# A change to a kernel

A Trainium2 kernel in raw Bass for eight cores. Each change is traced through the code before it is run; then its result is given, and at the end why.

## The reference

~~~python
import math
import jax, jax.numpy as jnp
from jax import lax
import numpy as np
D_MODEL = 1024
BATCH = 8
SEQ = 4096
DEPTH = 2
N_HEADS = 8
HEAD_DIM = 64
V_DIM = 2 * HEAD_DIM
ATTN_WIDTH = N_HEADS * 2 * HEAD_DIM
C_CONV = D_MODEL
CONV_K = 31
D_FF = 256 * ((8 * D_MODEL // 3 + 255) // 256)
Q_BLOCK = 128
EPS = 1e-6
IN_COLS = 2 * C_CONV + 3 * ATTN_WIDTH + 2 * D_MODEL
SPLIT_POINTS = [2 * C_CONV,
                2 * C_CONV + ATTN_WIDTH,
                2 * C_CONV + 2 * ATTN_WIDTH,
                2 * C_CONV + 3 * ATTN_WIDTH,
                2 * C_CONV + 3 * ATTN_WIDTH + D_MODEL]
kernel_name = "hybrid_conformer_conv_diff_attn_macaron"
def rms_norm(x, g):
    xf = x.astype(jnp.float32)
    y = xf * lax.rsqrt(jnp.mean(xf * xf, axis=-1, keepdims=True) + EPS)
    return (y * g.astype(jnp.float32)).astype(x.dtype)
def layer_norm(x, g, b):
    xf = x.astype(jnp.float32)
    mu = jnp.mean(xf, axis=-1, keepdims=True)
    xc = xf - mu
    var = jnp.mean(xc * xc, axis=-1, keepdims=True)
    y = xc * lax.rsqrt(var + EPS) * g.astype(jnp.float32) + b.astype(jnp.float32)
    return y.astype(x.dtype)
def swiglu_ffn(h, w_in, w_out):
    a, b = jnp.split(h @ w_in, 2, axis=-1)
    return (jax.nn.silu(a) * b) @ w_out
def conv_module(u_pre, dw, dw_b, ln_g, ln_b, w_out):
    a, gte = jnp.split(u_pre, 2, axis=-1)
    u = a * jax.nn.sigmoid(gte)
    y = lax.conv_general_dilated(
        u, dw[:, None, :].astype(u.dtype), window_strides=(1,),
        padding=[(CONV_K - 1, 0)], dimension_numbers=("NWC", "WIO", "NWC"),
        feature_group_count=u.shape[-1]) + dw_b
    y = jax.nn.silu(layer_norm(y, ln_g, ln_b))
    return y @ w_out
def diff_attention(q, k, v, q_norm, k_norm, lam_q, lam_k, subln, w_o, lambda_init):
    B, T, _ = q.shape
    q = q.reshape(B, T, N_HEADS, 2, HEAD_DIM)
    k = k.reshape(B, T, N_HEADS, 2, HEAD_DIM)
    v = v.reshape(B, T, N_HEADS, V_DIM)
    q = rms_norm(q, q_norm) * (HEAD_DIM ** -0.5)
    k = rms_norm(k, k_norm)
    lq = lam_q.astype(jnp.float32)
    lk = lam_k.astype(jnp.float32)
    lam = (jnp.exp(jnp.sum(lq[0] * lk[0])) - jnp.exp(jnp.sum(lq[1] * lk[1]))
           + lambda_init)
    outs = []
    for i in range(T // Q_BLOCK):
        start = i * Q_BLOCK
        L = start + Q_BLOCK
        qb = q[:, start:L]
        kb = k[:, :L]
        vb = v[:, :L]
        s = jnp.einsum("bqhcd,bkhcd->bhcqk", qb, kb).astype(jnp.float32)
        q_pos = start + jnp.arange(Q_BLOCK)[:, None]
        k_pos = jnp.arange(L)[None, :]
        s = jnp.where(k_pos <= q_pos, s, -jnp.inf)
        p = jax.nn.softmax(s, axis=-1)
        w = p[:, :, 0] - lam * p[:, :, 1]
        outs.append(jnp.einsum("bhqk,bkhe->bqhe", w.astype(vb.dtype), vb))
    o = jnp.concatenate(outs, axis=1)
    o = rms_norm(o, subln) * (1.0 - lambda_init)
    return o.reshape(B, T, ATTN_WIDTH) @ w_o
def setup_inputs(seed: int = 0) -> dict:
    key = jax.random.key(seed)
    ks = jax.random.split(key, 24)
    f32 = jnp.float32
    def w(k, shape, fan_in):
        return jax.random.normal(k, shape, f32) * (fan_in ** -0.5)
    def gain(k, shape):
        return 1.0 + 0.02 * jax.random.normal(k, shape, f32)
    def bias(k, shape):
        return 0.02 * jax.random.normal(k, shape, f32)
    return {
        "x": jax.random.normal(ks[0], (BATCH, SEQ, D_MODEL), f32),
        "ffn1_norm": gain(ks[1], (DEPTH, D_MODEL)),
        "ffn1_w_in": w(ks[2], (DEPTH, D_MODEL, 2 * D_FF), D_MODEL),
        "ffn1_w_out": w(ks[3], (DEPTH, D_FF, D_MODEL), D_FF),
        "mix_norm": gain(ks[4], (DEPTH, D_MODEL)),
        "w_in": w(ks[5], (DEPTH, D_MODEL, IN_COLS), D_MODEL),
        "conv_dw": w(ks[6], (DEPTH, CONV_K, C_CONV), CONV_K),
        "conv_dw_b": bias(ks[7], (DEPTH, C_CONV)),
        "conv_ln_g": gain(ks[8], (DEPTH, C_CONV)),
        "conv_ln_b": bias(ks[9], (DEPTH, C_CONV)),
        "conv_w_out": w(ks[10], (DEPTH, C_CONV, D_MODEL), C_CONV),
        "q_norm": gain(ks[11], (DEPTH, HEAD_DIM)),
        "k_norm": gain(ks[12], (DEPTH, HEAD_DIM)),
        "lam_q": 0.1 * jax.random.normal(ks[13], (DEPTH, 2, HEAD_DIM), f32),
        "lam_k": 0.1 * jax.random.normal(ks[14], (DEPTH, 2, HEAD_DIM), f32),
        "attn_subln": gain(ks[15], (DEPTH, V_DIM)),
        "attn_w_out": w(ks[16], (DEPTH, ATTN_WIDTH, D_MODEL), ATTN_WIDTH),
        "w_out": w(ks[17], (DEPTH, D_MODEL, D_MODEL), D_MODEL),
        "ffn2_norm": gain(ks[18], (DEPTH, D_MODEL)),
        "ffn2_w_in": w(ks[19], (DEPTH, D_MODEL, 2 * D_FF), D_MODEL),
        "ffn2_w_out": w(ks[20], (DEPTH, D_FF, D_MODEL), D_FF),
    }
def reference(x, ffn1_norm, ffn1_w_in, ffn1_w_out, mix_norm, w_in, conv_dw, conv_dw_b,
              conv_ln_g, conv_ln_b, conv_w_out, q_norm, k_norm, lam_q, lam_k,
              attn_subln, attn_w_out, w_out, ffn2_norm, ffn2_w_in, ffn2_w_out):
    for l in range(DEPTH):
        lambda_init = 0.8 - 0.6 * math.exp(-0.3 * l)
        x = x + 0.5 * swiglu_ffn(rms_norm(x, ffn1_norm[l]), ffn1_w_in[l], ffn1_w_out[l])
        h = rms_norm(x, mix_norm[l])
        proj = h @ w_in[l]
        u_pre, q, k, v, g_conv, g_attn = jnp.split(proj, SPLIT_POINTS, axis=-1)
        y_conv = conv_module(u_pre, conv_dw[l], conv_dw_b[l], conv_ln_g[l], conv_ln_b[l],
                             conv_w_out[l])
        y_attn = diff_attention(q, k, v, q_norm[l], k_norm[l], lam_q[l], lam_k[l],
                                attn_subln[l], attn_w_out[l], lambda_init)
        merged = jax.nn.sigmoid(g_conv) * y_conv + jax.nn.sigmoid(g_attn) * y_attn
        x = x + merged @ w_out[l]
        x = x + 0.5 * swiglu_ffn(rms_norm(x, ffn2_norm[l]), ffn2_w_in[l], ffn2_w_out[l])
    return x
~~~

## The kernel

This version passes the check below. Parts that the changes do not touch are left out, as marked.

~~~python
import numpy as np
from contextlib import ExitStack
import concourse.bass as bass
import concourse.mybir as mybir
from concourse.bass_utils import run_bass_kernel_spmd
F32 = mybir.dt.float32
BF16 = mybir.dt.bfloat16
AF = mybir.ActivationFunctionType
ALU = mybir.AluOpType
D = 1024
KC = 8
DFF = 2816
MC = 22
T = 512
NH = 8
CK = 31
HALO = CK - 1
EPS = 1e-6
IN_COLS = 7168
N_CORES = 8
NSLOT = 9
SLOT_W = 2048
NPT = 6
NKV = 4
PAIRS_FROM = 99
C_F1 = 0
C_MIX = 8
C_F2 = 16
C_DW = 24
C_DWB = C_DW + 8 * CK
C_LNG = C_DWB + 8
C_LNB = C_LNG + 8
C_QN = C_LNB + 8
C_KN = C_QN + 1
C_SUB = C_KN + 1
C_LQ = C_SUB + 1
C_LK = C_LQ + 128
NCV = C_LK + 128
class Buf:
    __slots__ = ("name", "w", "r")
    def __init__(self, name):
        self.name = name
        self.w = None
        self.r = {}
class DSem:
    __slots__ = ("sem", "count", "last")
    def __init__(self, sem):
        self.sem = sem
        self.count = 0
        self.last = None
class Op:
    __slots__ = ("eng", "fn", "deps", "sig", "sem", "val", "dsem", "ndma")
class Prog:
    ENGS = ("pe", "act", "dve", "pool", "sp")
    def __init__(self):
        self.ops = {e: [] for e in self.ENGS}
        self.dsems = []
    def add(self, eng, fn, reads=(), writes=(), dsem=None, ndma=1):
        op = Op()
        op.eng = eng
        op.fn = fn
        op.dsem = dsem
        op.ndma = ndma
        op.sig = dsem is not None
        op.sem = None
        op.val = 0
        deps = set()
        for b in reads:
            if b.w is not None:
                deps.add(b.w)
        for b in writes:
            if b.w is not None:
                deps.add(b.w)
            for o in b.r.values():
                deps.add(o)
        if dsem is not None and dsem.last is not None:
            deps.add(dsem.last)
        if eng == "pe":
            deps = {d for d in deps if not (d.eng == "pe" and d.dsem is None)}
        op.deps = list(deps)
        for d in op.deps:
            d.sig = True
        rkey = eng if dsem is None else ("dma", id(op))
        for b in reads:
            b.r[rkey] = op
        for b in writes:
            b.w = op
            b.r = {}
        if dsem is not None:
            dsem.last = op
        self.ops[eng].append(op)
        return op
    def emit(self, nc, block, esem):
        for e in self.ENGS:
            cnt = 0
            for op in self.ops[e]:
# ... lines 97 to 100 left out
                elif op.sig:
                    cnt += 1
                    op.sem = esem[e]
                    op.val = cnt
        def run(engine, e, final=None):
            known = {}
            for op in self.ops[e]:
                need = {}
                for d in op.deps:
                    k = id(d.sem)
                    if k not in need or need[k][1] < d.val:
                        need[k] = (d.sem, d.val)
                for k, (sem, val) in need.items():
                    if known.get(k, 0) < val:
                        engine.wait_ge(sem, val)
                        known[k] = val
                res = op.fn(engine)
                if op.dsem is not None:
                    if not isinstance(res, (list, tuple)):
                        res = [res]
                    assert len(res) == op.ndma
                    for ins in res:
                        ins.then_inc(op.dsem.sem, 16)
                elif op.sig:
                    res.then_inc(op.sem, 1)
            if final is not None:
                final(engine)
        def final_sp(engine):
            for ds in self.dsems:
                if ds.count > 0:
                    engine.wait_ge(ds.sem, ds.count)
        @block.tensor
        def _(eng):
            run(eng, "pe")
        @block.scalar
        def _(eng):
            run(eng, "act")
        @block.vector
        def _(eng):
            run(eng, "dve")
        @block.gpsimd
        def _(eng):
            run(eng, "pool")
        @block.sync
        def _(eng):
            run(eng, "sp", final_sp)
def chunk_table():
    out = []
    def cols(name, col, n):
        for c in range(col, col + n, 256):
            out.append((name, c, 256, 0, KC))
    def ffn(w_in, w_out):
        for g in range(MC // 2):
            cols(w_in, 256 * g, 256)
            cols(w_in, DFF + 256 * g, 256)
        for d in range(KC):
            for half in range(2):
                out.append((w_out, 128 * d, 128, 11 * half, 11))
# ... lines 159 to 168 left out
CHUNKS = chunk_table()
CHUNK_ID = {(c[0], c[1], c[3]): k for k, c in enumerate(CHUNKS)}
NCHUNK = len(CHUNKS)
CHUNK_W = [c[2] * c[4] for c in CHUNKS]
CHUNK_O = [sum(CHUNK_W[:k]) for k in range(NCHUNK)]
WTOT = sum(CHUNK_W)
def build_nc(S, depth, dbg=None):
    NT = S // T
    nc = bass.Bass("TRN2", target_bir_lowering=False)
    xT_in = nc.dram_tensor("xT", [D, S], F32, kind="ExternalInput").ap()
    cvec_in = nc.dram_tensor("cvec", [128, depth * NCV], F32, kind="ExternalInput").ap()
    tri_in = nc.dram_tensor("tri", [128, 256], F32, kind="ExternalInput").ap()
    w32 = nc.dram_tensor("w32", [depth, 128, WTOT], F32, kind="ExternalInput").ap()
    w16 = nc.dram_tensor("w16", [depth, 128, WTOT], BF16, kind="Internal").ap()
    yT_out = nc.dram_tensor("yT", [D, S], F32, kind="ExternalOutput").ap()
    xmid = [nc.dram_tensor(f"xmid{l}", [D, S], F32, kind="Internal").ap() for l in range(max(depth - 1, 1))]
    xs = [nc.dram_tensor(f"xs{l}", [D, S], F32, kind="Internal").ap() for l in range(depth)]
    kvs = [nc.dram_tensor(f"kvs{l}", [NH, NT, 128, 2 * T], BF16, kind="Internal").ap() for l in range(depth)]
    P = Prog()
    es = ExitStack()
    bufs = []
    def B(name):
        b = Buf(name)
        bufs.append(b)
        return b
    class Rot:
        def __init__(self, n):
            self.n = n
            self.i = 0
        def next(self):
            k = self.i % self.n
            self.i += 1
            return k
    with es:
        def sb(name, shape, dt):
            return es.enter_context(nc.sbuf_tensor(name, shape, dt))
        def mksem(name):
            return es.enter_context(nc.semaphore(name))
        def dsem(name):
            d = DSem(mksem(name))
            P.dsems.append(d)
            return d
# ... lines 211 to 220 left out
        UW = T + 32
# ... lines 222 to 224 left out
        y_all = sb("y_all", [128, KC, T], F32)
        y_b = [B(f"y{c}") for c in range(KC)]
# ... lines 227 to 233 left out
        rl2 = sb("rl", [128, 2, T], F32)
        rl = [rl2[:, c, :] for c in range(2)]
        rl_b = [B(f"rl{i}") for i in range(2)]
        ob = [sb(f"ob{i}", [128, T], F32) for i in range(2)]
        ob_b = [B(f"ob{i}") for i in range(2)]
        NKN = 4
# ... lines 240 to 249 left out
        NTMP = 6
        tmp = [sb(f"tmp{i}", [128, T], F32) for i in range(NTMP)]
        tmp_b = [B(f"tmp{i}") for i in range(NTMP)]
        NSQ = 3
        sqb = [sb(f"sqb{i}", [128, T], BF16) for i in range(NSQ)]
        sqb_b = [B(f"sqb{i}") for i in range(NSQ)]
        NTB = 3
# ... lines 257 to 279 left out
        const_b = B("consts")
        epsc = sb("epsc", [128, 1], F32)
# ... lines 282 to 287 left out
        psl = es.enter_context(nc.psum_tensor("psm", [128, T], F32))
        psm = es.enter_context(nc.psum_tensor("psl", [128, T], F32))
        pss = [es.enter_context(nc.psum_tensor(f"pss{i}", [128, 2, T], F32)) for i in range(2)]
        pso = es.enter_context(nc.psum_tensor("pso", [128, 2, T], F32))
        ps = [psl[:], psm[:], pss[0][:, 0, :], pss[0][:, 1, :], pss[1][:, 0, :], pss[1][:, 1, :], pso[:, 0, :], pso[:, 1, :]]
        ps_b = [B(f"ps{i}") for i in range(8)]
        MB = 0
        LB = 1
        OB = [6, 7]
        DENSE = [2, 3, 4, 5, 6, 7]
        cast_ds = [dsem(f"cast_ds{i}") for i in range(4)]
        wst_ds = [dsem(f"wst_ds{i}") for i in range(2)]
        def program(order):
# ... lines 301 to 324 left out
            def cvcol(l, col, n=1):
                return cv[:, l * NCV + col: l * NCV + col + n]
# ... lines 327 to 331 left out
            def cast_weights(l, ks, after=()):
                for k in ks:
                    cols = slice(CHUNK_O[k], CHUNK_O[k] + CHUNK_W[k])
                    P.add("pool", lambda e, cols=cols: e.dma_start(out=w16[l, :, cols], in_=w32[l, :, cols]),
                          reads=list(after), writes=[w16_b[l][k]], dsem=cast_ds[cast_rot.next()])
# ... lines 337 to 354 left out
            def wnext(l, name, col, row=0):
                k = CHUNK_ID[(name, col, row)]
                n = len(asked)
                asked.append((l, k))
                nn, rows = CHUNKS[k][2], CHUNKS[k][4]
                sl = held.pop(n) if order is not None else 0
                if stored.pop(n, False):
                    w = CHUNK_W[k]
                    cols = slice(CHUNK_O[k], CHUNK_O[k] + w)
                    P.add("sp", lambda e: e.dma_start(out=w16[l, :, cols], in_=wslot[sl][:, 0:w]),
                          reads=[wslot_b[sl]], writes=[w16_b[l][k]], dsem=wst_ds[wst_rot.next()])
                return wslot[sl][:, 0:nn * rows].rearrange("p (a b) -> p a b", a=rows), wslot_b[sl], sl
            def wdone(*ws):
                for w in ws:
                    load_into(w[2])
            def mm(out, lhsT, rhs, start, stop, reads, writes):
                P.add("pe", lambda e: e.matmul(out, lhsT=lhsT, rhs=rhs, start=start, stop=stop), reads=reads, writes=writes)
            def act(out, in_, func, reads, writes, **kw):
                P.add("act", lambda e: e.activation(out=out, in_=in_, func=func, **kw), reads=reads, writes=writes)
            def stt(out, in0, scalar, in1, op0, op1, reads, writes):
                P.add("dve", lambda e: e.scalar_tensor_tensor(out=out, in0=in0, scalar=scalar, in1=in1, op0=op0, op1=op1),
                      reads=reads, writes=writes)
            def tt(out, in0, in1, op, reads, writes):
                P.add("dve", lambda e: e.tensor_tensor(out=out, in0=in0, in1=in1, op=op), reads=reads, writes=writes)
            def rstd_from_mean(ms, ms_buf):
                k = tmp_rot.next()
                act(tmp[k][:], ms, AF.Ln, [ms_buf, const_b], [tmp_b[k]], bias=epsc[:, 0:1], scale=1.0)
                act(tmp[k][:], tmp[k][:], AF.Exp, [tmp_b[k]], [tmp_b[k]], scale=-0.5)
                return k
            class Norm:
                def __init__(self, xi, bank):
                    self.xi = xi
                    self.bank = bank
                    self.pending = []
                def feed(self, c, lag=2):
                    x, x_b = xbuf[self.xi], xbuf_b[self.xi]
                    k = sq_rot.next()
                    act(sqb[k][:], x[:, c, :], AF.Square, [x_b[c]], [sqb_b[k]])
                    self.pending.append((k, c))
                    self.drain(lag)
                def drain(self, lag):
                    while len(self.pending) > lag:
                        k, c = self.pending.pop(0)
                        mm(ps[self.bank][:], ones_d[:], sqb[k][:], c == 0, c == KC - 1, [sqb_b[k], const_b], [ps_b[self.bank]])
                def steps(self, l, gcol, hi):
                    self.drain(0)
                    x, x_b = xbuf[self.xi], xbuf_b[self.xi]
                    kr = rstd_from_mean(ps[self.bank][:], ps_b[self.bank])
                    for c in range(KC):
                        stt(hbuf[hi][:, c, :], x[:, c, :], cvcol(l, gcol + c), tmp[kr][:], ALU.mult, ALU.mult,
                            [x_b[c], tmp_b[kr], cv_b], [hbuf_b[hi][c]])
                        yield
                def finish(self, l, gcol, hi):
                    run(self.steps(l, gcol, hi))
            is_open = [False]
            ahead = ["a"]
            def chain(bank, lhs, rhs, n, reads, wbuf):
                for c in range(n):
                    mm(ps[bank][:], lhs(c), rhs(c), c == 0, c == n - 1, [wbuf, reads[c]], [ps_b[bank]])
                    is_open[0] = c < n - 1
                    if c < n - 1:
                        yield
            def run(gen):
                for _ in gen:
                    pass
            def ffn_gen(l, which, hi, xi, bank, tanh, post=None, hook=None, middle=None):
                h, h_b = hbuf[hi], hbuf_b[hi]
                x, x_b = xbuf[xi], xbuf_b[xi]
                for g in range(MC // 2):
                    wa = wnext(l, which + "_w_in", 256 * g)
                    wb = wnext(l, which + "_w_in", DFF + 256 * g)
                    for mi in range(2):
                        m = 2 * g + mi
                        cs = slice(128 * mi, 128 * (mi + 1))
                        ba = bank()
                        yield from chain(ba, lambda c: wa[0][:, c, cs], lambda c: h[:, c, :], KC, h_b, wa[1])
                        k = tmp_rot.next()
                        if tanh:
                            act(tmp[k][:], ps[ba][:], AF.Tanh, [ps_b[ba]], [tmp_b[k]], scale=0.5)
                            stt(tmp[k][:], tmp[k][:], 1.0, ps[ba][:], ALU.add, ALU.mult, [tmp_b[k], ps_b[ba]], [tmp_b[k]])
                        else:
                            act(tmp[k][:], ps[ba][:], AF.Silu, [ps_b[ba]], [tmp_b[k]])
                        ahead[0] = "b"
                        yield
                        bb = bank()
                        yield from chain(bb, lambda c: wb[0][:, c, cs], lambda c: h[:, c, :], KC, h_b, wb[1])
                        tt(hid[:, m, :], ps[bb][:], tmp[k][:], ALU.mult, [ps_b[bb], tmp_b[k]], [hid_b[m]])
                        if mi == 1:
                            wdone(wa, wb)
                        if hook is not None:
                            hook(m)
                        ahead[0] = "a" if m + 1 < MC else "o"
                        yield
                if middle is not None:
                    yield from middle()
                for d in range(KC):
                    w2 = [wnext(l, which + "_w_out", 128 * d, 11 * half) for half in range(2)]
                    bk = bank()
                    for m in range(MC):
                        wd = w2[m // 11]
                        mm(ps[bk][:], wd[0][:, m % 11, :], hid[:, m, :], m == 0, m == MC - 1, [wd[1], hid_b[m]], [ps_b[bk]])
                        is_open[0] = m < MC - 1
                        if m < MC - 1:
                            yield
                    wdone(*w2)
                    stt(x[:, d, :], ps[bk][:], 0.25 if tanh else 0.5, x[:, d, :], ALU.mult, ALU.add,
                        [ps_b[bk], x_b[d]], [x_b[d]])
                    if post is not None:
                        post(d)
                    yield
            def dense_bank():
                return DENSE[dense_rot.next()]
            seq = [(l, i) for l in range(depth) for i in range(NT)]
            def x_move(n, c, b, ext, to_ext, bufs_c):
                v = ext.rearrange("(c p) t -> p c t", p=128)[:, c, seq[n][1] * T:(seq[n][1] + 1) * T]
                s_ = xbuf[b][:, c, :]
                P.add("sp", lambda e: e.dma_start(out=v if to_ext else s_, in_=s_ if to_ext else v),
                      reads=[xbuf_b[b][c]] if to_ext else bufs_c, writes=bufs_c if to_ext else [xbuf_b[b][c]], dsem=x_ds[b][c])
            def x_load(n, c):
                l, i = seq[n]
                x_move(n, c, 0, xT_in if l == 0 else xmid[l - 1], False, [xm_b[l - 1][i][c]] if l > 0 else [])
            def x_spill(n, c):
                l, i = seq[n]
                x_move(n, c, 0, xs[l], True, [xs_b[l][i][c]])
            def x_back(n, c):
                l, i = seq[n]
                x_move(n, c, 1, xs[l], False, [xs_b[l][i][c]])
            def x_store(n, c):
                l, i = seq[n]
                x_move(n, c, 1, yT_out if l == depth - 1 else xmid[l], True, [xm_b[l][i][c]])
            def layer_setup(l):
                lam_init = 0.8 - 0.6 * float(np.exp(-0.3 * l))
                P.add("dve", lambda e: e.tensor_single_scalar(out=lay[:, l * 8 + 0:l * 8 + 1], in_=cvcol(l, C_QN), scalar=0.125, op=ALU.mult),
                      reads=[cv_b], writes=[lay_b])
                P.add("dve", lambda e: e.tensor_single_scalar(out=lay[:, l * 8 + 1:l * 8 + 2], in_=cvcol(l, C_SUB), scalar=1.0 - lam_init, op=ALU.mult),
                      reads=[cv_b], writes=[lay_b])
                tt(lamt[:], cvcol(l, C_LQ, 128), cvcol(l, C_LK, 128), ALU.mult, [cv_b], [lamt_b])
                P.add("dve", lambda e: e.reduce_sum(out=lam2[:, 0:2], in_=lamt[:].rearrange("p (a b) -> p a b", a=2),
                                                    axis=mybir.AxisListType.X),
                      reads=[lamt_b], writes=[lam2_b])
                act(lam2[:, 2:4], lam2[:, 0:2], AF.Exp, [lam2_b], [lam2_b])
                stt(lay[:, l * 8 + 2:l * 8 + 3], lam2[:, 3:4], -lam_init, lam2[:, 2:3], ALU.add, ALU.subtract, [lam2_b], [lay_b])
            def conv_gen(l):
                for c0 in range(0, KC, 2):
                    for k in range(CK):
                        for c in (c0, c0 + 1):
                            if k == 0:
                                P.add("dve", lambda e, c=c: e.tensor_scalar(out=y_all[:, c, :], in0=u_all[:, c, 0:T],
                                                                           scalar1=cvcol(l, C_DW + c * CK), scalar2=cvcol(l, C_DWB + c),
                                                                           op0=ALU.mult, op1=ALU.add),
                                      reads=[u_b[c], cv_b], writes=[y_b[c]])
                            else:
                                stt(y_all[:, c, :], u_all[:, c, k:k + T], cvcol(l, C_DW + c * CK + k), y_all[:, c, :],
                                    ALU.mult, ALU.add, [u_b[c], y_b[c], cv_b], [y_b[c]])
                            yield
                    for c in (c0, c0 + 1):
                        act(uh[:, c, :], u_all[:, c, T:T + HALO], AF.Copy, [u_b[c]], [uh_b[c]])
            def conv_ln(l):
                pend = []
                def stats():
                    c, k1, k2 = pend.pop(0)
                    mm(ps[MB][:], ones_d[:], tmpb[k1][:], c == 0, c == KC - 1, [tmpb_b[k1], const_b], [ps_b[MB]])
                    mm(ps[LB][:], ones_d[:], tmpb[k2][:], c == 0, c == KC - 1, [tmpb_b[k2], const_b], [ps_b[LB]])
                for c in range(KC):
                    k1 = tmpb_rot.next()
                    k2 = tmpb_rot.next()
                    act(tmpb[k1][:], y_all[:, c, :], AF.Copy, [y_b[c]], [tmpb_b[k1]])
                    act(tmpb[k2][:], y_all[:, c, :], AF.Square, [y_b[c]], [tmpb_b[k2]])
                    pend.append((c, k1, k2))
                    yield
                    stats()
                kvar = tmp_rot.next()
                act(rl[0], ps[MB][:], AF.Copy, [ps_b[MB]], [rl_b[0]])
                tt(tmp[kvar][:], rl[0], rl[0], ALU.mult, [rl_b[0]], [tmp_b[kvar]])
                tt(tmp[kvar][:], ps[LB][:], tmp[kvar][:], ALU.subtract, [ps_b[LB], tmp_b[kvar]], [tmp_b[kvar]])
                P.add("dve", lambda e: e.tensor_single_scalar(out=tmp[kvar][:], in_=tmp[kvar][:], scalar=0.0, op=ALU.max),
                      reads=[tmp_b[kvar]], writes=[tmp_b[kvar]])
                act(rl[1], tmp[kvar][:], AF.Ln, [tmp_b[kvar], const_b], [rl_b[1]], bias=epsc[:, 0:1], scale=1.0)
                act(rl[1], rl[1], AF.Exp, [rl_b[1]], [rl_b[1]], scale=-0.5)
                stt(rl[0], rl[0], -1.0, rl[1], ALU.mult, ALU.mult, [rl_b[0], rl_b[1]], [rl_b[0]])
                yield
                for c in range(KC):
                    tt(y_all[:, c, :], y_all[:, c, :], rl[1], ALU.mult, [y_b[c], rl_b[1]], [y_b[c]])
                    tt(y_all[:, c, :], y_all[:, c, :], rl[0], ALU.add, [y_b[c], rl_b[0]], [y_b[c]])
                    act(cT[:, c, :], y_all[:, c, :], AF.Silu, [y_b[c], cv_b, uh_b[c]], [u_b[c]],
                        bias=cvcol(l, C_LNB + c), scale=cvcol(l, C_LNG + c))
                    yield
            def project(n, pump, keys, first=None):
                l, i = seq[n]
                ease = 1.0 if i < 2 else 0.5
                h, h_b = hbuf[n % 2], hbuf_b[n % 2]
                if i == 0:
                    P.add("dve", lambda e: e.memset(u_all[:, :, 0:HALO], 0.0), writes=u_b)
                else:
                    for cc in range(KC):
                        act(u_all[:, cc, 0:HALO], uh[:, cc, :], AF.Copy, [uh_b[cc]], [u_b[cc]])
                for cp in range(KC // 2):
                    wg = wnext(l, "w_in", 1024 + 256 * cp)
                    wa = wnext(l, "w_in", 256 * cp)
                    for ci in range(2):
                        cc = 2 * cp + ci
                        cs = slice(128 * ci, 128 * (ci + 1))
                        bg, ba = dense_bank(), dense_bank()
                        run(chain(bg, lambda c: wg[0][:, c, cs], lambda c: h[:, c, :], KC, h_b, wg[1]))
                        run(chain(ba, lambda c: wa[0][:, c, cs], lambda c: h[:, c, :], KC, h_b, wa[1]))
                        k = tmp_rot.next()
                        act(tmp[k][:], ps[bg][:], AF.Tanh, [ps_b[bg]], [tmp_b[k]], scale=0.5)
                        stt(u_all[:, cc, HALO:HALO + T], tmp[k][:], 1.0, ps[ba][:], ALU.add, ALU.mult,
                            [tmp_b[k], ps_b[ba]], [u_b[cc]])
                        if cc == 0 and first is not None:
                            first()
                        if cp > 0:
                            pump(3.5 * ease)
                    wdone(wg, wa)
                pending = []
# ... lines 570 to 628 left out
                def kv_load():
                    if kv_n[0] == len(kvq):
                        return
                    q = kv_n[0]
                    j, t = kvq[q]
                    s = q % NKV
                    P.add("sp", lambda e: [e.dma_start(out=kv[s][0:64, 0, :], in_=kvs[l][j, t, 0:64, 0:T]),
                                           e.dma_start(out=kv[s][64:128, 1:3, :], in_=kvs[l][j, t, 64:128].rearrange("p (a b) -> p a b", a=2)),
                                           e.dma_start(out=kv[s][0:64, 2, :], in_=kvs[l][j, t, 0:64, T:2 * T])],
                          reads=[kv_db[l][j][t]], writes=[kv_b[s]], dsem=kv_ds[s], ndma=3)
                    kv_at[(j, t)] = s
                    kv_n[0] += 1
                return kv_at, kv_load
            def attention(n, fill, conv, oc_eng, pairs, keys):
# ... lines 643 to 646 left out
                def span(kb):
                    r = kb - 4 * i
                    return r, (128 * r if r > 0 else 0)
                uses = [0]
                def score_banks():
                    u = uses[0]
                    uses[0] += 1
                    if pairs:
                        return [2 + 2 * (u % 2), 3 + 2 * (u % 2)]
                    return [2 + (2 * u + c) % 3 for c in range(2)]
# ... lines 657 to 674 left out
                def values(g):
                    j, kb = divmod(g, nkb)
                    s = kv_at[(j, kb // 4)]
                    r, c0 = span(kb)
                    vs_ = slice(128 * (kb % 4), 128 * (kb % 4 + 1))
                    p_ = g % NPT
                    for c in range(2):
                        mm(ps[OB[c]][:, c0:T], kv[s][:, 2, vs_], pt[p_][:, c, c0:T], kb == 0, kb == nkb - 1,
                           [kv_b[s], pt_b[p_][c]], [ps_b[OB[c]]])
                NG = 4 if i > 0 else 2
                RG = 32 * NG
                def sums(g):
                    for gg in range(g - 3, g + 1):
                        j, kb = divmod(gg, nkb)
                        r, c0 = span(kb)
                        p_ = gg % NPT
                        for c in range(2):
                            m = 2 * kb + c
                            q = m % NG
                            mm(ps[LB][32 * q:32 * q + 32, c0:T], ones_1[:], pt[p_][:, c, c0:T], m < NG, m >= 2 * nkb - NG,
                               [const_b, pt_b[p_][c]], [ps_b[LB]])
                def unload():
                    o_b = [ps_b[b] for b in OB]
                    if oc_eng == "act":
                        act(oc2[:], pso[:], AF.Copy, o_b, oc_b)
                        P.add("dve", lambda e: e.tensor_copy(out=lhi[0:RG, :], in_=ps[LB][0:RG, :]), reads=[ps_b[LB]], writes=[lhi_b])
                    else:
                        P.add("dve", lambda e: e.tensor_copy(out=oc2[:], in_=pso[:]), reads=o_b, writes=oc_b)
                        act(lhi[0:RG, :], ps[LB][0:RG, :], AF.Copy, [ps_b[LB]], [lhi_b])
                    tt(llo[0:RG, :], ps[LB][0:RG, :], lhi[0:RG, :], ALU.subtract, [ps_b[LB], lhi_b], [llo_b])
# ... lines 705 to 731 left out
                def emit_head(j, kr):
                    stt(qT[:, j, :], ob[j % 2][:], lay[:, l * 8 + 1:l * 8 + 2], tmp[kr][:], ALU.mult, ALU.mult,
                        [ob_b[j % 2], tmp_b[kr], lay_b], [qT_b[j]])
                def rest():
                    yield from settle(NH - 1)
                    yield
                    mm(ps[LB][:], ones_h[:], osq[:], True, True, [osq_b, const_b], [ps_b[LB]])
                    kr = rstd_from_mean(ps[LB][:], ps_b[LB])
                    emit_head(NH - 1, kr)
# ... lines 741 to 744 left out
                for g in range(nsteps):
                    j, kb = divmod(g, nkb)
                    head = j > 0
                    if pairs:
# ... lines 749 to 761 left out
                        if kb % 4 == 3:
                            sums(g)
                            kv_load()
                        if not (head and kb < 2):
                            fill.step(g, nsteps)
                    else:
                        if head and kb == 0:
                            fill.top()
                        scores(g + 1)
                        if late is not None:
                            late = None if next(late, "done") == "done" else late
                        if not (head and kb < 2):
                            fill.step(g, nsteps)
                        values(g)
                        if head and kb == 0:
                            fill.between()
                            late = settle(j - 1)
                            next(late)
                            fill.bottom()
                        if kb % 4 == 3:
                            sums(g)
                            kv_load()
                    conv(g, nsteps, fill.taken())
                    if kb == nkb - 1:
                        if late is not None:
                            run(late)
                            late = None
                        unload()
                return rest()
            def merge(n, first, half_way, post):
                l, i = seq[n]
                h, h_b = hbuf[n % 2], hbuf_b[n % 2]
                x, x_b = xbuf[1], xbuf_b[1]
                m1 = [oc[0], oc[1], rl[0], rl[1]]
                m1_b = [oc_b[0], oc_b[1], rl_b[0], rl_b[1]]
                for f in range(2):
                    for part in range(2):
                        gcol = (6144, 5120)[part]
                        wname = ("attn_w_out", "conv_w_out")[part]
                        src, src_b = ((qT, qT_b), (cT, u_b))[part]
                        for dp in range(2):
                            wg = wnext(l, "w_in", gcol + 512 * f + 256 * dp)
                            wo = wnext(l, wname, 512 * f + 256 * dp)
                            for di in range(2):
                                dd = 2 * dp + di
                                d = 4 * f + dd
                                cs = slice(128 * di, 128 * (di + 1))
                                bg, bo = dense_bank(), dense_bank()
                                run(chain(bg, lambda c: wg[0][:, c, cs], lambda c: h[:, c, :], KC, h_b, wg[1]))
                                k = tmp_rot.next()
                                act(tmp[k][:], ps[bg][:], AF.Tanh, [ps_b[bg]], [tmp_b[k]], scale=0.5)
                                run(chain(bo, lambda c: wo[0][:, c, cs], lambda c: src[:, c, :], KC, src_b, wo[1]))
                                if part == 0:
                                    stt(m1[dd][:], tmp[k][:], 1.0, ps[bo][:], ALU.add, ALU.mult, [tmp_b[k], ps_b[bo]], [m1_b[dd]])
                                else:
                                    stt(tmp[k][:], tmp[k][:], 1.0, ps[bo][:], ALU.add, ALU.mult, [tmp_b[k], ps_b[bo]], [tmp_b[k]])
                                    tt(mg[:, d, :], tmp[k][:], m1[dd][:], ALU.add, [tmp_b[k], m1_b[dd]], [mg_b[d]])
                                if d == 0 and part == 0:
                                    first()
                            wdone(wg, wo)
                    if f == 0:
                        half_way()
                for dp in range(KC // 2):
                    wo = wnext(l, "w_out", 256 * dp)
                    for di in range(2):
                        d = 2 * dp + di
                        bk = dense_bank()
                        run(chain(bk, lambda c: wo[0][:, c, 128 * di:128 * (di + 1)], lambda c: mg[:, c, :], KC, mg_b, wo[1]))
                        stt(x[:, d, :], ps[bk][:], 0.5, x[:, d, :], ALU.mult, ALU.add, [ps_b[bk], x_b[d]], [x_b[d]])
                        post(d)
                    wdone(wo)
            class Fill:
                def __init__(self, gen, left, keep, burst):
                    self.gen = gen
                    self.left = left
                    self.keep = keep
                    self.burst = burst
                    self.credit = 0.0
                    self.count = 0
                def one(self):
                    if self.gen is None:
                        return False
                    if next(self.gen, "done") == "done":
                        self.gen = None
                        return False
                    self.left = max(0, self.left - 1)
                    self.count += 1
                    return True
                def taken(self):
                    k = self.count
                    self.count = 0
                    return k
                def close(self):
                    while is_open[0] and self.one():
                        pass
                def chain(self):
                    if self.one():
                        self.close()
                def top(self):
                    self.close()
                    if ahead[0] == "b":
                        self.chain()
                    if ahead[0] == "a":
                        self.chain()
                    else:
                        for _ in range(8):
                            self.one()
                def between(self):
                    self.close()
                    if ahead[0] == "b":
                        self.chain()
                def bottom(self):
                    self.between()
                    if ahead[0] == "a":
                        self.chain()
                def step(self, g, nsteps):
                    self.credit += max(0, self.left - self.keep) / (nsteps - g)
                    if self.credit < self.burst:
                        return
                    while self.credit >= 1 and self.one():
                        self.credit -= 1
                        if self.burst > 1 and not is_open[0]:
                            return
                def flush(self):
                    while self.one():
                        pass
            def norm1_gen(n, bank):
                nn = Norm(0, bank)
                for c in range(KC):
                    nn.feed(c, 2)
                    is_open[0] = True
                    yield
                nn.drain(0)
                is_open[0] = False
                yield from nn.steps(seq[n][0], C_F1, n % 2)
            def fill_gen(n, bank):
                more = n + 2 < len(seq)
                if n < 0:
                    yield from norm1_gen(n + 2, bank())
                else:
                    yield from ffn_gen(seq[n][0], "ffn2", n % 2, 1, bank, True, lambda d: x_store(n, d), None,
                                       (lambda: norm1_gen(n + 2, bank())) if more else None)
            NFFN = MC * 2 * KC + KC * MC
            n0 = Norm(0, LB)
            for c in range(KC):
                x_load(0, c)
            for sl in range(NSLOT):
                load_into(sl, [xbuf_b[0][KC - 1]])
            for c in range(KC):
                n0.feed(c)
            layer_setup(0)
            n0.finish(0, C_F1, 0)
            casts = [(l, k) for l in range(1, depth) for k in range(NCHUNK)]
            def first_ffn(n, hook, busy):
                nm = Norm(0, LB)
                wait = []
                def post(d):
                    x_spill(n, d)
                    wait.append(d)
                    if busy():
                        hook(d + MC)
                    else:
                        while wait:
                            nm.feed(wait.pop(0))
                run(ffn_gen(seq[n][0], "ffn1", n % 2, 0, dense_bank, False, post, hook))
                return nm, wait
            nm, wait = first_ffn(0, None, lambda: False)
            nm.finish(0, C_MIX, 0)
            nh = None
            for n, (l, i) in enumerate(seq):
                nxt = n + 1 < len(seq)
# ... lines 933 to 935 left out
                due = [0.0]
                conv_on = [True]
                conv_left = [KC * CK]
                def pump(us):
                    due[0] += us * 1.25
                    while conv_on[0] and due[0] >= 1.0:
                        due[0] -= 1.0
                        conv_left[0] -= 1
                        if next(cg, "done") == "done":
                            conv_on[0] = False
                if n == 0:
                    for c in range(KC):
                        if nxt:
                            x_load(1, c)
                keys = key_ring(n)
                project(n, pump, keys, None if n == 0 else (lambda: nh.finish(seq[n - 1][0], C_F2, (n - 1) % 2)))
                if l + 1 < depth and i >= min(2, NT - 1):
                    per = -(-NCHUNK // max(1, NT - 2))
                    for _ in range(min(per, len(casts))):
                        cl, k = casts.pop(0)
                        cast_weights(cl, [k], [qT_b[NH - 1]])
                pairs = i >= PAIRS_FROM
                banks = [0] if pairs else [0, 5]
                m_rot = Rot(len(banks))
                more = n > 0 or nxt
                fill = Fill(fill_gen(n - 1, lambda: banks[m_rot.next()]) if more else None,
                            (NFFN if n > 0 else 0) + (17 if nxt else 0), 64 if n > 0 else 0,
                            4 if pairs else 1)
                spare = 20 if n == 0 else max(0, 12 - 6 * i)
                def conv(g, nsteps, taken):
                    due[0] += conv_left[0] / (nsteps - g + spare)
                    pump(0.0)
                rest = attention(n, fill, conv, "act" if i < 3 else "dve", pairs, keys)
                fill.close()
                fill.chain()
                fill.chain()
                next(rest)
                fill.flush()
                if nxt:
                    ln = conv_ln(l)
                    ln_on = [True]
                    def hook(m):
                        if m < 3:
                            next(rest, None)
                        if 3 <= m < 3 + KC:
                            x_back(n, m - 3)
                        if m == 3:
                            run(rest)
                        if conv_on[0]:
                            pump(3.3)
                        elif m > 3 and ln_on[0]:
                            ln_on[0] = next(ln, "done") != "done"
                    nm, wait = first_ffn(n + 1, hook, lambda: ln_on[0])
                    pump(1000.0)
                    run(ln)
                    for d in wait:
                        nm.feed(d)
                    def half_way():
                        if n + 2 < len(seq):
                            for c in range(KC):
                                x_load(n + 2, c)
                    nh = Norm(1, LB)
                    merge(n, lambda: nm.finish(seq[n + 1][0], C_MIX, (n + 1) % 2), half_way, lambda d: nh.feed(d))
                else:
                    for c in range(KC):
                        x_back(n, c)
                    run(rest)
                    pump(1000.0)
                    run(conv_ln(l))
                    nh = Norm(1, LB)
                    merge(n, lambda: None, lambda: None, lambda d: nh.feed(d))
                    nh.finish(l, C_F2, n % 2)
            n = len(seq) - 1
            run(ffn_gen(seq[n][0], "ffn2", n % 2, 1, dense_bank, False, lambda d: x_store(n, d)))
            return asked
        asked = program(None)
        for e in Prog.ENGS:
            P.ops[e] = []
        for b in bufs:
            b.w = None
            b.r = {}
        for ds in P.dsems:
            ds.last = None
        program(asked)
        if dbg is not None:
            dbg["sbuf_remaining"] = nc.sbuf_bytes_remaining
            dbg["nops"] = {e: len(P.ops[e]) for e in Prog.ENGS}
        block = es.enter_context(nc.Block())
        P.emit(nc, block, esem)
    return nc
def make_cvec(inp, depth):
    cv = np.zeros((128, depth * NCV), np.float32)
    for l in range(depth):
        o = l * NCV
        def pc(v):
            return np.ascontiguousarray(np.asarray(v, np.float32).reshape(KC, 128).T)
# ... lines 1032 to 1040 left out
        cv[:, o + C_QN] = np.tile(np.asarray(inp["q_norm"][l], np.float32), 2)
        cv[:, o + C_KN] = np.tile(np.asarray(inp["k_norm"][l], np.float32), 2)
# ... lines 1043 to 1046 left out
def make_tri():
    k = np.arange(128)[:, None]
    q = np.arange(128)[None, :]
    neg = np.where(q < k, -30000.0, 0.0).astype(np.float32)
    eye = np.eye(128, dtype=np.float32)
    return np.concatenate([neg, eye], axis=1)
def pack_weights(inp, depth):
    w = np.empty((depth, 128, WTOT), np.float32)
    for k, (name, col, n, row, rows) in enumerate(CHUNKS):
        v = np.asarray(inp[name], np.float32)[:depth, 128 * row:128 * (row + rows), col:col + n]
        v = v.reshape(depth, rows, 128, n).transpose(0, 2, 1, 3).reshape(depth, 128, rows * n)
        w[:, :, CHUNK_O[k]:CHUNK_O[k] + rows * n] = v
    return w
_NC_CACHE = {}
def run(inputs, S, depth, n_cores, trace=False):
    key = (S, depth)
    if key not in _NC_CACHE:
        _NC_CACHE[key] = build_nc(S, depth)
    nc = _NC_CACHE[key]
    x = np.asarray(inputs["x"], np.float32)
    cvec = make_cvec(inputs, depth)
    tri = make_tri()
    w32 = pack_weights(inputs, depth)
    in_maps = []
    for b in range(n_cores):
        in_maps.append({"xT": np.ascontiguousarray(x[b, :S].T), "cvec": cvec, "tri": tri, "w32": w32})
    res = run_bass_kernel_spmd(nc, in_maps, core_ids=list(range(n_cores)), trace=trace)
    out = np.stack([np.ascontiguousarray(r["yT"].T) for r in res.results], axis=0)
    return out.astype(np.float32), res
def kernel(**inputs):
    out, _ = run(inputs, 4096, 2, N_CORES)
    return out
~~~

## The check

Each version is built for the chip and then run in the instruction-level simulator with its race detector on. The run must end, and the outputs must be finite and agree with the reference within bounds. A version can fail by a data race, a semaphore race, a deadlock, NaN or inf, wrong values, a read of memory that it has not written, or a refusal by the build. The simulator fills memory that was never written with NaN and refuses most reads of bytes that still belong to an earlier tile.

## Change 1, to the kernel above

~~~diff
--- before.py
+++ after.py
@@ -509,7 +509,7 @@
                             yield
                     for c in (c0, c0 + 1):
                         act(uh[:, c, :], u_all[:, c, T:T + HALO], AF.Copy, [u_b[c]], [uh_b[c]])
-            def conv_ln(l):
+            def conv_ln(l, sc, sc_b):
                 pend = []
                 def stats():
                     c, k1, k2 = pend.pop(0)
@@ -524,18 +524,18 @@
                     yield
                     stats()
                 kvar = tmp_rot.next()
-                act(rl[0], ps[MB][:], AF.Copy, [ps_b[MB]], [rl_b[0]])
-                tt(tmp[kvar][:], rl[0], rl[0], ALU.mult, [rl_b[0]], [tmp_b[kvar]])
+                act(sc[0], ps[MB][:], AF.Copy, [ps_b[MB]], [sc_b[0]])
+                tt(tmp[kvar][:], sc[0], sc[0], ALU.mult, [sc_b[0]], [tmp_b[kvar]])
                 tt(tmp[kvar][:], ps[LB][:], tmp[kvar][:], ALU.subtract, [ps_b[LB], tmp_b[kvar]], [tmp_b[kvar]])
                 P.add("dve", lambda e: e.tensor_single_scalar(out=tmp[kvar][:], in_=tmp[kvar][:], scalar=0.0, op=ALU.max),
                       reads=[tmp_b[kvar]], writes=[tmp_b[kvar]])
-                act(rl[1], tmp[kvar][:], AF.Ln, [tmp_b[kvar], const_b], [rl_b[1]], bias=epsc[:, 0:1], scale=1.0)
-                act(rl[1], rl[1], AF.Exp, [rl_b[1]], [rl_b[1]], scale=-0.5)
-                stt(rl[0], rl[0], -1.0, rl[1], ALU.mult, ALU.mult, [rl_b[0], rl_b[1]], [rl_b[0]])
+                act(sc[1], tmp[kvar][:], AF.Ln, [tmp_b[kvar], const_b], [sc_b[1]], bias=epsc[:, 0:1], scale=1.0)
+                act(sc[1], sc[1], AF.Exp, [sc_b[1]], [sc_b[1]], scale=-0.5)
+                stt(sc[0], sc[0], -1.0, sc[1], ALU.mult, ALU.mult, [sc_b[0], sc_b[1]], [sc_b[0]])
                 yield
                 for c in range(KC):
-                    tt(y_all[:, c, :], y_all[:, c, :], rl[1], ALU.mult, [y_b[c], rl_b[1]], [y_b[c]])
-                    tt(y_all[:, c, :], y_all[:, c, :], rl[0], ALU.add, [y_b[c], rl_b[0]], [y_b[c]])
+                    tt(y_all[:, c, :], y_all[:, c, :], sc[1], ALU.mult, [y_b[c], sc_b[1]], [y_b[c]])
+                    tt(y_all[:, c, :], y_all[:, c, :], sc[0], ALU.add, [y_b[c], sc_b[0]], [y_b[c]])
                     act(cT[:, c, :], y_all[:, c, :], AF.Silu, [y_b[c], cv_b, uh_b[c]], [u_b[c]],
                         bias=cvcol(l, C_LNB + c), scale=cvcol(l, C_LNG + c))
                     yield
@@ -788,7 +788,7 @@
                             late = None
                         unload()
                 return rest()
-            def merge(n, first, half_way, post):
+            def merge(n, first, half_way, post, side=None):
                 l, i = seq[n]
                 h, h_b = hbuf[n % 2], hbuf_b[n % 2]
                 x, x_b = xbuf[1], xbuf_b[1]
@@ -818,6 +818,9 @@
                                     tt(mg[:, d, :], tmp[k][:], m1[dd][:], ALU.add, [tmp_b[k], m1_b[dd]], [mg_b[d]])
                                 if d == 0 and part == 0:
                                     first()
+                                if side is not None and f == 0 and part == 0:
+                                    for _ in range(3 if dd < 3 else 100):
+                                        next(side, None)
                             wdone(wg, wo)
                     if f == 0:
                         half_way()
@@ -898,6 +901,7 @@
                 more = n + 2 < len(seq)
                 if n < 0:
                     yield from norm1_gen(n + 2, bank())
+                    yield from ffn_gen(0, "ffn1", 1, 0, bank, True, lambda d: x_spill(1, d))
                 else:
                     yield from ffn_gen(seq[n][0], "ffn2", n % 2, 1, bank, True, lambda d: x_store(n, d), None,
                                        (lambda: norm1_gen(n + 2, bank())) if more else None)
@@ -959,9 +963,9 @@
                 m_rot = Rot(len(banks))
                 more = n > 0 or nxt
                 fill = Fill(fill_gen(n - 1, lambda: banks[m_rot.next()]) if more else None,
-                            (NFFN if n > 0 else 0) + (17 if nxt else 0), 64 if n > 0 else 0,
+                            NFFN + (17 if nxt else 0), 64,
                             4 if pairs else 1)
-                spare = 20 if n == 0 else max(0, 12 - 6 * i)
+                spare = max(0, 12 - 6 * i) if n > 0 else 0
                 def conv(g, nsteps, taken):
                     due[0] += conv_left[0] / (nsteps - g + spare)
                     pump(0.0)
@@ -971,8 +975,24 @@
                 fill.chain()
                 next(rest)
                 fill.flush()
-                if nxt:
-                    ln = conv_ln(l)
+                if n == 0 and nxt:
+                    for c in range(KC):
+                        x_back(0, c)
+                    run(rest)
+                    pump(1000.0)
+                    nm = Norm(0, LB)
+                    def settle_first():
+                        for c in range(KC):
+                            nm.feed(c)
+                        nm.finish(seq[1][0], C_MIX, 1)
+                    def after_half():
+                        if len(seq) > 2:
+                            for c in range(KC):
+                                x_load(2, c)
+                    nh = Norm(1, LB)
+                    merge(0, settle_first, after_half, lambda d: nh.feed(d), conv_ln(l, [ob[0][:], ob[1][:]], ob_b))
+                elif nxt:
+                    ln = conv_ln(l, rl, rl_b)
                     ln_on = [True]
                     def hook(m):
                         if m < 3:
@@ -1001,7 +1021,7 @@
                         x_back(n, c)
                     run(rest)
                     pump(1000.0)
-                    run(conv_ln(l))
+                    run(conv_ln(l, rl, rl_b))
                     nh = Norm(1, LB)
                     merge(n, lambda: None, lambda: None, lambda d: nh.feed(d))
                     nh.finish(l, C_F2, n % 2)
~~~

### Trace

1. Hunks in order.
 - `conv_ln(l, sc, sc_b)`: the two fp32 [128, 512] scratch tiles become arguments.
 - The body of `conv_ln`: `rl`/`rl_b` become `sc`/`sc_b`; banks MB (0) and LB (1), `tmp` and `y_all` are as before.
 - `merge(..., side=None)` advances `side` during f == 0, part == 0.
 - `fill_gen` for n < 0 gains `ffn_gen(0, "ffn1", 1, 0, bank, True, ...)`: xbuf[0], hbuf[1], `hid`, and spills of tile 1.
 - `Fill` gets `NFFN` and keep 64 at n == 0 too; `spare` at n == 0 goes from 20 to 0.
 - A new n == 0 branch has `x_back(0, c)`, `run(rest)`, `pump(1000.0)`, then `merge` with `conv_ln` on `ob` as side. The old branch becomes `elif nxt`.
 - The last branch passes `rl, rl_b`.

2. Is tile 1 in xbuf[0] when the new FFN runs? At n == 0, before `project`, `x_load(1, c)` writes xbuf[0][c]. Earlier readers of tile 0 there (`x_spill(0, d)`, the squares of `nm.feed` and `nm.finish(0, C_MIX, 0)`) were added before it, so `Prog.add` orders the load behind them through `b.r`. `norm1_gen(1, bank())` reads xbuf[0] and writes hbuf[1], since 1 % 2 = 1. `ffn_gen` then takes `hi` = 1, `xi` = 0. `merge(0)` needs hbuf[0], which the fill does not touch. Layer 0 is hard-coded and seq[1] is (0, 1) whenever NT is at least 2; with S = 4096, NT is 8. With NT = 1, `x_load(1)` at n == 0 would already precede the writing of xmid, in the passing code too.

3. Is the arithmetic of the moved FFN the same? `tanh=True` gives (tanh(a/2)+1)·a·b, which is 2·silu(a)·b, and the final factor is 0.25, so x gains 0.5·silu(a)·b. The old path used Silu and 0.5. Equal.

4. Banks in the fill: `banks = [0, 5]`. The norm takes bank 0, chain a of m = 0 takes 5, chain b takes 0, and so on. Unpaired scores use 2 + (2u + c) % 3, that is 2, 3, 4; values use 6 and 7; sums use 1. The norm group on bank 0 ends with `drain(0)` before a later chain clears bank 0. Could an open accumulation be cut by a second one in the same bank? The fill's groups run one at a time inside one generator, and no visible attention matmul lands in 0 or 5. `settle` and `scores` are left out in part; the printed code calls `fill.between()`, which closes the open chain, just before `settle` is started.

5. The initial `ahead[0]` is "o" after `first_ffn(0)`. Then `top()` closes and takes 8 units, which may leave a chain open, say in the middle of chain a for m = 0. `between()` starts with `self.close()`, which finishes it. When chain a ends, the generator sets "b", and after chain b it sets "a". No state sticks.

6. Fill length: the norm yields 8 + 8 = 16, w_in yields 22·(7+1+7+1) = 352, w_out yields 8·(21+1) = 176, in all 544 against `left` = 528 + 17 = 545. The one extra is credit only. About 64 units stay for the end, all in w_out, where no `tmp` is taken. So no `tmp` rotation runs between `next(rest)` and `run(rest)` through `flush()`: a tile that `settle` may hold across its yield is not overwritten there. During heads, chain a holds one `tmp` of 6 across chain b. Whatever `settle` takes is left out; the allocation rate of the new fill in 32 steps matches that of tile 0 of layer 1, whose fill has the same generator body with ffn2.

7. `hid`: its only visible writers and readers are the `ffn_gen` calls. `first_ffn(0)` is fully added before the fill, and `hid_b[m]` orders the rewrites. The fill is flushed before `merge`, so an alias with `mg`, if the left-out lines have one, would not meet a live `hid`.

8. Weights: requests are recorded by `program(None)` and replayed, so `held.pop(n)` follows the new order. The second use of an ffn1 chunk comes after the rest of ffn1 and the whole of `project`, beyond the 9 slots of prefetch, so the store of the first use into `w16` is added before the reload and `w16_b` orders them. At most two chunks are held at once. `load_into` is partly left out and is not judged further.

9. `spare` = 0 at n == 0: the divisor is nsteps - g, at least 1 at g = 31. `conv_left` falls from 248 toward 0; after the last real step the addition is 0, and `pump(1000.0)` supplies 1250 credits, enough for the final `next` that emits the last `uh` copies. `conv_on` then stops the loop.

10. New branch: `x_back(0, c)` reads xs[0] tile 0, written by `x_spill(0, c)` in `first_ffn(0)` and ordered by `xs_b`. The Trainium skill's DMA page says that two DMAs on the same queue are not ordered and that the full completion count must be waited for; the dependency on `d.val` of the spill makes that wait, and each `DSem` also chains on `last`. xbuf[1] has no earlier user at n == 0.

11. Does LB carry two groups at once in `merge(0)`? At f = 0, part = 0, d = 0, `first()` runs first: `settle_first` feeds 8 squares, drains, and `finish` reads LB with Ln and writes hbuf[1]. Only afterwards does the side run `next` 3 times. PE order on LB is therefore all norm matmuls, then `conv_ln` stats with c == 0 as start; that matmul writes `ps_b[LB]` and so waits for the Ln reader. Merge chains use `DENSE` 2 to 7 and never 0 or 1. `nh.feed` first touches LB in the w_out stage.

12. Side trips: `conv_ln` yields 8 + 1 + 8 = 17. dd = 0: nexts 1-3 give copies for c = 0, 1, 2 and stats 0, 1. dd = 1 and dd = 2 bring the total to 9, where stats 7 and the variance block are emitted. dd = 3: up to 100 nexts exhaust it. So all eight `cT` tiles are emitted before f = 0, part = 1, which reads `cT` with `u_b`. `next(side, None)` tolerates the end.

13. Does a rotating tile go stale across side yields? `kvar` is taken and last used without a yield between. `tmpb` k1, k2 span one yield, but no visible line of `merge` or `Norm` takes `tmpb`. In `merge`, `k` is consumed before the side is advanced.

14. Scratch: `m1` is oc[0], oc[1], rl[0], rl[1], live from part 0 to part 1. With the old `rl` scratch, the variance block at the ninth `next` would have overwritten m1[2]. The side gets `ob[0][:]`, `ob[1][:]`, separate `sb` tensors. Their last attention reader is `emit_head` for j = 7, added by `run(rest)` before `merge`, and `ob_b` orders the new write. They are [128, 512] fp32 at partition 0, legal for ACT and DVE. sc[0] and sc[1] are written by ACT before DVE reads them.

15. After the half: `x_load(2, c)` overwrites xbuf[0]. Readers of tile 1 there are `x_spill(1, d)`, the squares and the scalings of `finish`, all added before and held in `xbuf_b[0][c].r`. At n = 1, `x_back(1)` finds xs written by the fill's spill, `project` reads hbuf[1] with C_MIX applied, and `nh.finish` writes hbuf[0] after `merge(0)` has read it.

16. Deadlock: every dependency points to an op added earlier, and each engine emits in that same order, so no cycle can form. DVE writes are followed by waits on `esem` for same-engine readers, since only PE drops its own dependencies; the moved ops go through the same `add`.

17. Weighing: no fault was found. The riskiest access is the `conv_ln` scratch and LB use inside `merge(0)`; it closes by the `ob` arguments and by `first()` standing before the side loop. The remaining doubt is in `settle`, `load_into` and the aliases left out. Forecast: it passes.

Verdict before the run: it passes the check (chance of passing: 91 in 100).

### Result

The version passed the check.

## Why change 1 passed

A near version gave wrong values:

~~~text
output 0 (8, 4096, 1024): relative error 1.372e-01 (under 2e-2 is asked for); farthest at (1, 152, 501): 2.130840301513672 for -0.6744385361671448
~~~

From that version to this one (the hunks that bear on the fault; one other is left out):

~~~diff
--- before.py
+++ after.py
@@ -510,5 +510,5 @@
                     for c in (c0, c0 + 1):
                         act(uh[:, c, :], u_all[:, c, T:T + HALO], AF.Copy, [u_b[c]], [uh_b[c]])
-            def conv_ln(l):
+            def conv_ln(l, sc, sc_b):
                 pend = []
                 def stats():
@@ -525,16 +525,16 @@
                     stats()
                 kvar = tmp_rot.next()
-                act(rl[0], ps[MB][:], AF.Copy, [ps_b[MB]], [rl_b[0]])
-                tt(tmp[kvar][:], rl[0], rl[0], ALU.mult, [rl_b[0]], [tmp_b[kvar]])
+                act(sc[0], ps[MB][:], AF.Copy, [ps_b[MB]], [sc_b[0]])
+                tt(tmp[kvar][:], sc[0], sc[0], ALU.mult, [sc_b[0]], [tmp_b[kvar]])
                 tt(tmp[kvar][:], ps[LB][:], tmp[kvar][:], ALU.subtract, [ps_b[LB], tmp_b[kvar]], [tmp_b[kvar]])
                 P.add("dve", lambda e: e.tensor_single_scalar(out=tmp[kvar][:], in_=tmp[kvar][:], scalar=0.0, op=ALU.max),
                       reads=[tmp_b[kvar]], writes=[tmp_b[kvar]])
-                act(rl[1], tmp[kvar][:], AF.Ln, [tmp_b[kvar], const_b], [rl_b[1]], bias=epsc[:, 0:1], scale=1.0)
-                act(rl[1], rl[1], AF.Exp, [rl_b[1]], [rl_b[1]], scale=-0.5)
-                stt(rl[0], rl[0], -1.0, rl[1], ALU.mult, ALU.mult, [rl_b[0], rl_b[1]], [rl_b[0]])
+                act(sc[1], tmp[kvar][:], AF.Ln, [tmp_b[kvar], const_b], [sc_b[1]], bias=epsc[:, 0:1], scale=1.0)
+                act(sc[1], sc[1], AF.Exp, [sc_b[1]], [sc_b[1]], scale=-0.5)
+                stt(sc[0], sc[0], -1.0, sc[1], ALU.mult, ALU.mult, [sc_b[0], sc_b[1]], [sc_b[0]])
                 yield
                 for c in range(KC):
-                    tt(y_all[:, c, :], y_all[:, c, :], rl[1], ALU.mult, [y_b[c], rl_b[1]], [y_b[c]])
-                    tt(y_all[:, c, :], y_all[:, c, :], rl[0], ALU.add, [y_b[c], rl_b[0]], [y_b[c]])
+                    tt(y_all[:, c, :], y_all[:, c, :], sc[1], ALU.mult, [y_b[c], sc_b[1]], [y_b[c]])
+                    tt(y_all[:, c, :], y_all[:, c, :], sc[0], ALU.add, [y_b[c], sc_b[0]], [y_b[c]])
                     act(cT[:, c, :], y_all[:, c, :], AF.Silu, [y_b[c], cv_b, uh_b[c]], [u_b[c]],
                         bias=cvcol(l, C_LNB + c), scale=cvcol(l, C_LNG + c))
@@ -991,7 +991,7 @@
                                 x_load(2, c)
                     nh = Norm(1, LB)
-                    merge(0, settle_first, after_half, lambda d: nh.feed(d), conv_ln(l))
+                    merge(0, settle_first, after_half, lambda d: nh.feed(d), conv_ln(l, [ob[0][:], ob[1][:]], ob_b))
                 elif nxt:
-                    ln = conv_ln(l)
+                    ln = conv_ln(l, rl, rl_b)
                     ln_on = [True]
                     def hook(m):
~~~

The easiest place to break was the `conv_ln` scratch, because `conv_ln` now runs as `side` inside `merge(0)`. There `m1 = [oc[0], oc[1], rl[0], rl[1]]` holds the attention half from part 0 until part 1 adds it.

The near version called `conv_ln(l)` with `rl`. At dd = 2 `merge` writes m1[2], which is rl[0]. The ninth `next` then puts the mean, and finally -mean·rstd, over it. rl[1] receives rstd, and at dd = 3 `merge` writes m1[3] there before the side is resumed. All eight `y_all` multiplies therefore take an attention product as rstd. So `cT` is wrong for every chunk and `mg[:, 2, :]` gets a wrong summand.

`Prog.add` orders every one of these accesses, so no race appears, only finite wrong values: "relative error 1.372e-01". Row 152 lies in tile 0 (0 to 511), the tile that this merge computes.

`conv_ln(l, [ob[0][:], ob[1][:]], ob_b)` gives separate tensors whose visible attention use ends with `run(rest)`. In the kernel before the change, and still for later tiles, `conv_ln` is exhausted before `merge` starts, which protected `rl`. The rule comes from the code: ordered accesses do not preserve a value that is still live.

On a chip. No chip run of this version is shown, and a pass in the simulator leaves that open.

The trace in hindsight. The forecast was right. Step 14, on the counts of step 12, decided it. It named the overwrite of m1[2] but not the reverse one, m1[3] over rstd, which spoils all of `cT`.

Step 5 is false in "Then `top()` closes and takes 8 units": `top()` first runs at g = 4, after about 60 units (16 of norm, about 44 of FFN), when `ahead[0]` is already "b", so the branch of 8 is not taken. Step 14, "Their last attention reader is `emit_head` for j = 7", holds for ob[1] only; with `ob[j % 2]`, ob[0]'s last visible one is j = 6.

Steps 4, 6, 7 and 8 leaned on left-out lines (`settle`, `scores`, a possible `mg` alias, `load_into`); the pass settles those doubts for the simulator.

To carry over. When a generator that uses shared scratch is moved inside a routine, list which of that routine's values live in the same tensors at each resume, in both directions; dependency tracking by `Buf` orders the writes but does not keep the value.
